# Preparation of the staging buffer for the cos/sin tables in a rotary-embedding kernel

A Trainium2 kernel in Tile, reviewed for correctness before it was run.

## The reference

~~~python
import numpy as np
def setup_inputs():
    batch, seq, heads, dim = (16, 512, 16, 64)
    return {'x': np.random.randn(batch, seq, heads, dim).astype(np.float32), 'cos': np.random.randn(seq, dim // 2).astype(np.float32), 'sin': np.random.randn(seq, dim // 2).astype(np.float32)}
def reference(x: np.ndarray, cos: np.ndarray, sin: np.ndarray) -> np.ndarray:
    batch, seq, heads, dim = x.shape
    half_dim = dim // 2
    x1, x2 = (x[..., :half_dim].copy(), x[..., half_dim:].copy())
    cos = cos[None, :, None, :].copy()
    sin = sin[None, :, None, :].copy()
    rotated_first = x1[..., :half_dim // 2] * cos[..., :half_dim // 2] - x1[..., half_dim // 2:] * sin[..., :half_dim // 2]
    rotated_second = x1[..., :half_dim // 2] * sin[..., :half_dim // 2] + x1[..., half_dim // 2:] * cos[..., :half_dim // 2]
    return np.concatenate([rotated_first, rotated_second, x2], axis=-1).astype(np.float32)
import numpy as _np_drawn
_drawn = setup_inputs
def setup_inputs():
    _np_drawn.random.seed(70126179)
    return _drawn()
~~~

## The kernel before

This version passed the check below.

~~~python
from contextlib import ExitStack
import concourse.bass as bass
import concourse.tile as tile
from concourse import bass_utils, mybir
from concourse._compat import with_exitstack
@with_exitstack
def kernel_body(
    ctx: ExitStack,
    tc: tile.TileContext,
    x: bass.AP,
    cos: bass.AP,
    sin: bass.AP,
    out: bass.AP,
):
    nc = tc.nc
    fp32 = mybir.dt.float32
    P = 128
    B, S, H, D = x.shape
    Q = D // 4
    HF = D // 2
    K = 16
    T = B * S // (P * K)
    PB = S // K
    REP = P // PB
    R = H * D
    NS = 3
    KC = K // 2
    KM = 13
    xf = x.rearrange("b s h d -> (b s h d)").rearrange("(t p f) -> t p f", t=T, p=P)
    of = out.rearrange("b s h d -> (b s h d)").rearrange("(t p f) -> t p f", t=T, p=P)
    cosf = cos.rearrange("(p k) j -> p (k j)", k=K)
    sinf = sin.rearrange("(p k) j -> p (k j)", k=K)
    const_pool = ctx.enter_context(tc.tile_pool(name="const", bufs=1))
    b_pool = ctx.enter_context(tc.tile_pool(name="bp", bufs=1, space=bass.MemoryType.PSUM))
    ring = const_pool.tile([P, NS, K, H, D], fp32)
    stage = const_pool.tile([P, 2, K, HF], fp32)
    spun = const_pool.tile([P, 2 * K, Q], fp32)
    packed = const_pool.tile([PB, 2 * K, Q], fp32)
    table = const_pool.tile([P, 2, K, 2, Q], fp32)
    def rows(t, lo, hi):
        return ring[:, t % NS, lo:hi].rearrange("p k h d -> p (k h d)")
    def load(t, lo=0, hi=K):
        return nc.sync.dma_start(out=rows(t, lo, hi), in_=xf[t, :, lo * R : hi * R])
    def store(t, lo=0, hi=K, queue=nc.sync):
        return queue.dma_start(out=of[t, :, lo * R : hi * R], in_=rows(t, lo, hi))
    nc.vector.memset(stage[:, :, :, 0:Q], 0.0)
    spread = stage.rearrange("(j b) t k i -> j b t (k i)", b=REP)
    nc.gpsimd.dma_start(out=spread[:, 0, 0], in_=cosf)
    nc.gpsimd.dma_start(out=spread[:, 0, 1], in_=sinf)
    load(0)
    load(1)
    load(2, 0, KC)
    PQ = PB // REP
    nc.vector.stream_shuffle(
        out=spun[:],
        in_=stage.rearrange("p t k j -> p (t k) j")[:, :, 0:Q],
        mask=[j % PQ * REP for j in range(PB)],
    )
    for q in reversed(range(REP)):
        n = PQ * (q + 1)
        nc.vector.tensor_copy(out=packed[0:n], in_=spun[q * PB : q * PB + n])
    for r in range(REP):
        nc.vector.tensor_copy(
            out=table[r * PB : (r + 1) * PB].rearrange("p t k c j -> p (t k) c j"),
            in_=packed.unsqueeze(2).to_broadcast((PB, 2 * K, 2, Q)),
        )
    C = table[:, 0].rearrange("p k c j -> p k (c j)")
    Sn = table[:, 1].rearrange("p k c j -> p k (c j)")
    def rotate(t, lo, hi):
        x1 = ring[:, t % NS, lo:hi, :, 0:HF]
        c = C[:, lo:hi].unsqueeze(2).to_broadcast((P, hi - lo, H, HF))
        s = Sn[:, lo:hi].unsqueeze(2).to_broadcast((P, hi - lo, H, HF))
        b_full = b_pool.tile([P, KC, H, HF], fp32, name="b_t")
        b_t = b_full[:, 0 : hi - lo]
        nc.vector.tensor_mul(out=b_t, in0=x1, in1=s)
        nc.vector.tensor_mul(out=x1, in0=x1, in1=c)
        nc.vector.tensor_sub(
            out=x1[:, :, :, 0:Q], in0=x1[:, :, :, 0:Q], in1=b_t[:, :, :, Q:HF]
        )
        return nc.vector.tensor_add(
            out=x1[:, :, :, Q:HF], in0=x1[:, :, :, Q:HF], in1=b_t[:, :, :, 0:Q]
        )
    rotate(0, 0, KC)
    rotate(0, KC, K)
    store(0)
    load(2, KC, K)
    load(3)
    rotate(1, 0, KC)
    rotate(1, KC, K)
    behind_loads = store(1)
    rotate(2, 0, KC)
    near = rotate(2, KC, KM)
    rotate(2, KM, K)
    store(2, queue=nc.gpsimd)
    tc.add_manual_dep(
        behind_loads.ins,
        near.ins.name,
        mybir.DependencyInfo(mybir.DependencyClass.Sync, mybir.DependencyReason.DATA),
        reason="the store follows the loads at the DMA engines",
    )
    rotate(3, 0, KC)
    rotate(3, KC, K)
    store(3)
_INS = ['x', 'cos', 'sin']
_OUTS = [((16, 512, 16, 64), 'float32')]
def kernel(**inputs):
    import numpy as _np
    import concourse.bacc as _bacc
    import concourse.tile as _tile
    from concourse import mybir as _mybir
    from concourse.bass_utils import run_bass_kernel_spmd as _run
    nc = _bacc.Bacc("TRN2", target_bir_lowering=False, num_devices=1)
    arrays, args = {}, []
    for name in _INS:
        a = _np.ascontiguousarray(inputs[name])
        if a.dtype.kind in "iu":
            a = a.astype(_np.int64)
        arrays[f"in_{name}_dram"] = a
        args.append(nc.dram_tensor(f"in_{name}_dram", a.shape, _mybir.dt.from_np(a.dtype), kind="ExternalInput").ap())
    for i, (shape, dtype) in enumerate(_OUTS):
        dt = _mybir.dt.from_np(_np.dtype(dtype))
        args.append(nc.dram_tensor(f"out_{i}_dram", shape, dt, kind="ExternalOutput").ap())
    with _tile.TileContext(nc) as tc:
        kernel_body(tc, *args)
    r = _run(nc, [arrays], core_ids=[0])
    got = tuple(r.results[0][f"out_{i}_dram"] for i in range(len(_OUTS)))
    return got[0]
~~~

## The change

The kernel rotates the first half of each head, keeping x in a three-slot SBUF ring and building a per-partition cos/sin table once at the start. The two small tables land on every fourth partition of `stage`; a stream shuffle and a few copies then pack them and replicate them to all 128 partitions. This version lets the two table DMAs start without an earlier vector instruction on `stage`, because the shuffle mask selects only partitions that the DMAs fill. That shortens the path to the first rotation.

~~~diff
--- before.py
+++ after.py
@@ -42,9 +42,8 @@
     def load(t, lo=0, hi=K):
         return nc.sync.dma_start(out=rows(t, lo, hi), in_=xf[t, :, lo * R : hi * R])
     def store(t, lo=0, hi=K, queue=nc.sync):
         return queue.dma_start(out=of[t, :, lo * R : hi * R], in_=rows(t, lo, hi))
-    nc.vector.memset(stage[:, :, :, 0:Q], 0.0)
     spread = stage.rearrange("(j b) t k i -> j b t (k i)", b=REP)
     nc.gpsimd.dma_start(out=spread[:, 0, 0], in_=cosf)
     nc.gpsimd.dma_start(out=spread[:, 0, 1], in_=sinf)
     load(0)
~~~

## The check

The check is the build for the chip, then a run in the instruction-level simulator with its race detector on. The run must end, and the outputs must be finite and agree with the reference within bounds. The ways it can end:

A. it passes
B. a data race: two accesses to the same memory (SBUF, PSUM or DRAM) that nothing orders, a PSUM bank conflict among them
C. a semaphore race: a wait that different increments can meet, or an increment or clear that is not ordered with a wait and can change what the wait sees
D. deadlock or hang: instructions wait on each other for ever, whether the build finds the cycle, the simulator stops, or the run times out
E. NaN or inf turns up in an output or on the way
F. wrong values: finite, but they differ from the reference by more than the check allows
G. a read of memory that was never written or still holds another tile's data, or an access out of bounds
H. the build refuses the kernel: no space, an operand or instruction that the hardware rules do not allow, or a check of the builder such as low-precision accumulation
I. the chip stops the program with an error

## The review, before the run

**Sizes.** B=16, S=512, H=16, D=64, so Q=16, HF=32, K=16, T=4, PB=32, REP=4, PQ=8.

**`stage`: who writes it.** After the change only the two GpSimd DMAs into `spread[:, 0, 0]` and `spread[:, 0, 1]` write it. `"(j b) t k i -> j b t (k i)"` with b=4 and index 0 picks partitions 0, 4, 8, …, 124. That is 32 partitions of 128, each with all K·HF = 512 elements for t=0 and t=1. Partitions with p % 4 of 1, 2 or 3 now have no writer. The deleted `nc.vector.memset(stage[:, :, :, 0:Q], 0.0)` was their only writer, and it covered exactly the columns that are read later.

**`stage`: who reads it.** The only reader is `stream_shuffle` with `in_=stage.rearrange("p t k j -> p (t k) j")[:, :, 0:Q]`. Its access pattern covers all 128 partitions, so 96 of them, with 512 floats each, are read without ever having been written. The simulator holds NaN there. This is the place that deserves the least trust.

**Does the unwritten data reach a result?** The mask is `j % PQ * REP`, which gives 0, 4, …, 28 repeated four times within each 32-partition group. Every selected source is a multiple of 4 and was written by DMA.
- `spun[32q + j]` is table row 8q + j % 8.
- The reversed copies write `packed[0:32]`, `[0:24]`, `[0:16]` and `[0:8]` from q = 3, 2, 1, 0, which leaves `packed[j]` equal to row j.
- The outputs would therefore be finite and right, if the instruction is allowed to run.

The question is whether the simulator judges the operand or only the selected lanes. The instruction's input names all 128 partitions, and a check on operands sees 96 unwritten ones before the mask is applied. The old memset cleared just the 0:Q columns that the shuffle reads and nothing else, which suggests it existed to make that operand legal. If only outputs are checked, the change passes.

**Ordering on `stage`.** The shuffle overlaps both DMA destinations, so Tile makes it wait for both. Dropping the memset removes one write-after-write edge and adds no unordered pair. The first write of `stage` is now a DMA; each const tile has its own tag and one slot, so allocation order does not matter.

**Space.** `ring` is 3·16·16·64·4 = 192 KiB per partition; the other const tiles add 4+2+2+4 = 12 KiB. The total of 204 KiB is unchanged and fits the roughly 208 KiB the Trainium skill's SBUF page gives as usable.

**`table`.** Four copies write partitions 0–31, 32–63, 64–95 and 96–127 from `packed`, covering everything `rotate` reads.

**`ring`.** `load(3)` reuses slot 0 after `store(0)`; Tile sees the overlap and orders it. The loads cover each slot before `rotate` reads it; slot 2 is loaded in two halves, and both precede `rotate(2, …)` through data dependencies.

**PSUM `b_t`.** The tile is 8·16·32·4 = 16 KiB per partition, all eight banks, with one slot. Only VectorE writes and reads it. The partial rotates over 5 and 3 rows write the same subset they read.

**Manual dependency.** `store(1)` waits for `near`, which does not depend on `store(1)`, so there is no cycle. The change does not touch it.

**Numerics.** The arithmetic is fp32 throughout, and the rotate formula is unchanged: x1·c − x2·s and x2·c + x1·s.

**Chances.** A 31%, B 2%, C 1%, D 1%, E 18%, F 1%, G 44%, H 2%, I 0%.

Forecast: G

## The result

The version read memory that it had not written, or went out of bounds.

~~~text
RuntimeError: Attempt to read data for sbuf tensor stage_62 (id: 7) accessed memory that's partially uninitialized
~~~

## The repair

A later version passed the same check. Against the failing version:

~~~diff
--- before.py
+++ after.py
@@ -26,8 +26,8 @@
     NS = 3
     KC = K // 2
     KM = 13
-    xf = x.rearrange("b s h d -> (b s h d)").rearrange("(t p f) -> t p f", t=T, p=P)
-    of = out.rearrange("b s h d -> (b s h d)").rearrange("(t p f) -> t p f", t=T, p=P)
+    xf = x.rearrange("(g t) (j k) h d -> t g j (k h d)", t=T, k=K)
+    of = out.rearrange("(g t) (j k) h d -> t g j (k h d)", t=T, k=K)
     cosf = cos.rearrange("(p k) j -> p (k j)", k=K)
     sinf = sin.rearrange("(p k) j -> p (k j)", k=K)
     const_pool = ctx.enter_context(tc.tile_pool(name="const", bufs=1))
@@ -40,9 +40,10 @@
     def rows(t, lo, hi):
         return ring[:, t % NS, lo:hi].rearrange("p k h d -> p (k h d)")
     def load(t, lo=0, hi=K):
-        return nc.sync.dma_start(out=rows(t, lo, hi), in_=xf[t, :, lo * R : hi * R])
+        return nc.sync.dma_start(out=rows(t, lo, hi), in_=xf[t, :, :, lo * R : hi * R])
     def store(t, lo=0, hi=K, queue=nc.sync):
-        return queue.dma_start(out=of[t, :, lo * R : hi * R], in_=rows(t, lo, hi))
+        return queue.dma_start(out=of[t, :, :, lo * R : hi * R], in_=rows(t, lo, hi))
+    nc.vector.memset(stage[:, :, :, 0:Q], 0.0)
     spread = stage.rearrange("(j b) t k i -> j b t (k i)", b=REP)
     nc.gpsimd.dma_start(out=spread[:, 0, 0], in_=cosf)
     nc.gpsimd.dma_start(out=spread[:, 0, 1], in_=sinf)
~~~

## Which parts matter

Each of these was run through the same check:

- only the part of the repair at lines 29 to 30 (from `xf = x.rearrange("b s h d -> (b s h d)").rearrange("(t p f) -> t p f",`) of the failing version: was refused by the build ("IndexError: slice (Some(0), Some(16384), None) for dimension 2 is out of range [0, 32] for [4, 4, 32, 16384] /   line 123, in kernel: kernel_body(tc, *args) /   line 49, in kernel_body: load(0)")
- only the part of the repair at lines 43 to 45 (from `return nc.sync.dma_start(out=rows(t, lo, hi), in_=xf[t, :, lo * R : hi`) of the failing version: was refused by the build ("IndexError: too many indices for AP: access pattern is 3-dimensional, but 4 were indexed /   line 124, in kernel: kernel_body(tc, *args) /   line 50, in kernel_body: load(0)")

## Why

**The fault.** The change deletes `nc.vector.memset(stage[:, :, :, 0:Q], 0.0)`. After that, `stage` has only two writers, the DMAs into `spread[:, 0, 0]` and `spread[:, 0, 1]`. The view `"(j b) t k i -> j b t (k i)"` with b = REP = 4 and index 0 selects partitions 0, 4, 8, …, 124. That is 32 of 128 partitions; the other 96 have no writer.

The only reader of `stage` is the `stream_shuffle`, whose input is `stage.rearrange("p t k j -> p (t k) j")[:, :, 0:Q]`. This pattern names all 128 partitions and 2·16·16 = 512 floats in each. Both DMAs are done when the shuffle runs, since it depends on them, yet three quarters of its input partitions were never written. The simulator stops with "accessed memory that's partially uninitialized" on `stage_62`. "Partially" fits 32 written partitions out of 128. The message names no instruction, but the code has no other read of `stage`.

**Why the mask does not help.** `mask=[j % PQ * REP for j in range(PB)]` gives 0, 4, …, 28, four times over. Only DMA-filled partitions are selected, so the unwritten ones supply no value to `spun`. The check looks at the bytes the operand covers, and the mask did not exempt the unselected partitions from it.

**The repair.** The line that removes the fault is the restored memset. It writes columns 0:Q of every partition for both tables, which is exactly what the shuffle reads. The DMAs then overwrite every fourth partition.

The runs of parts do not isolate this line, because the build refused both.
- The first changes only `xf` and `of`. They become 4-D while `load` still indexes three dimensions, so the slice 0 to 16384 falls on a dimension of size 32.
- The second indexes four dimensions of a 3-D pattern. Its `load(0)` stands at line 50, one lower than in the failing version, so the memset was evidently in it, but the build stopped before that could matter.

What decides is the kernel before the change. It is the failing version plus this one line, and it passed the check. The memset alone is therefore sufficient.

The new `xf`, `of`, `load` and `store` lines have nothing to do with the fault. They change which batches form a tile, from four consecutive ones to every fourth one. A partition still holds the same 16 sequence positions. The two halves of that edit only build together.

**Cure or silence.** For the output values, the zeros are as unused as the unwritten bytes were. If zeros had reached the table, the earlier version would not have matched the reference. The memset makes a wide operand defined; it does not correct a wrong number.

**Not settled.** The failing run stopped at the read, so it does not show what its outputs would have been. No run shows whether another way of narrowing the input would satisfy the check.

## On a chip

Probably only the checker objects: the mask selects written partitions alone, so whatever bytes lie in the other 96 should not reach `spun`. This rests on the code and on the Trainium skill's "GPSIMD Engine Reference" page, which says that the shuffle permutes and broadcasts with no reduction path; no run on a chip is shown.

## The review in hindsight

The review was right, in both letter and cause. The deciding step was to list the writers of `stage` after the change, "Partitions with p % 4 of 1, 2 or 3 now have no writer", and to set that against the reader, whose "access pattern covers all 128 partitions".

It then worked out that the mask selects only written partitions, and so put the remaining question correctly: "whether the simulator judges the operand or only the selected lanes". It took the extent of the deleted memset, just the 0:Q columns that the shuffle reads, as the sign that the operand had to be fully written. The run bears that out.

One small slip did not affect the verdict: "removes one write-after-write edge" is low by one, since the memset overlapped the destinations of both table DMAs.

## What to carry to other kernels

When a change removes a memset, list the remaining writers of the buffer partition by partition and compare them with the full access pattern of every reader. A shuffle mask that picks only written partitions kept neither the unselected ones out of the operand nor the simulator from refusing the read. If the cleared region matches what a later instruction reads, treat the clear as part of that instruction's input even when its zeros never reach a result.
